# A change to a kernel

A Trainium2 kernel in Tile for eight cores. Each change is traced through the code before it is run; then its result is given, and at the end why.

## The inputs

From the reference program:

~~~python
D_MODEL = 1024
BATCH = 1
SEQ = 512
DEPTH = 1
N_META = 16
D_FF = 2816
EPS = 1e-6
FOURIER_GROUPS = 8
FOURIER_GROUP_DIM = 64
D_FOURIER = FOURIER_GROUPS * FOURIER_GROUP_DIM
D_SCONV = 512
SCONV_WIDTH = 3
DN_HEADS = 4
DN_HEAD_DIM = 128
D_DN = DN_HEADS * DN_HEAD_DIM
DN_CONV_WIDTH = 3
CHUNK = 64
N_BRANCH = 3
PROJ_SIZES = (D_FOURIER, 3 * D_SCONV, 3 * D_DN, D_DN, 2 * DN_HEADS, 2 * DN_HEADS, N_BRANCH * D_MODEL)
D_IN_PROJ = D_FOURIER + 3 * D_SCONV + 3 * D_DN + D_DN + 4 * DN_HEADS + N_BRANCH * D_MODEL
kernel_name = "hybrid_fourier_shortconv_gdn_encoder"
_drawn_inputs = setup_float32
def setup_float32(seed: int = 0) -> dict:
    key = jax.random.key(0)
    ks = jax.random.split(key, 20)
    f32 = jnp.float32
    def dense(k, shape, fan_in):
        return jax.random.normal(k, shape, f32) * fan_in ** -0.5
    x = jax.random.normal(ks[0], (BATCH, SEQ, D_MODEL), f32)
    meta_tokens = jax.random.normal(ks[1], (N_META, D_MODEL), f32)
    norm_gains = 1.0 + 0.05 * jax.random.normal(ks[2], (DEPTH, 6, D_MODEL), f32)
    ffn1_wi = dense(ks[3], (DEPTH, D_MODEL, 2 * D_FF), D_MODEL)
    ffn1_wo = dense(ks[4], (DEPTH, D_FF, D_MODEL), D_FF)
    ffn2_wi = dense(ks[5], (DEPTH, D_MODEL, 2 * D_FF), D_MODEL)
    ffn2_wo = dense(ks[6], (DEPTH, D_FF, D_MODEL), D_FF)
    w_in = dense(ks[7], (DEPTH, D_MODEL, D_IN_PROJ), D_MODEL)
    sconv_w = dense(ks[8], (DEPTH, SCONV_WIDTH, D_SCONV), SCONV_WIDTH)
    dn_conv_w = dense(ks[9], (DEPTH, DN_CONV_WIDTH, 3 * D_DN), DN_CONV_WIDTH)
    dn_A_log = jnp.log(jax.random.uniform(ks[10], (DEPTH, 2, DN_HEADS), f32, 1.0, 16.0))
    dt = jnp.exp(jax.random.uniform(ks[11], (DEPTH, 2, DN_HEADS), f32,
                                    math.log(1e-3), math.log(1e-1)))
    dn_dt_bias = dt + jnp.log(-jnp.expm1(-dt))
    dn_norm = 1.0 + 0.05 * jax.random.normal(ks[12], (DEPTH, DN_HEAD_DIM), f32)
    w_fourier = dense(ks[13], (DEPTH, D_FOURIER, D_MODEL), D_FOURIER)
    w_sconv_out = dense(ks[14], (DEPTH, D_SCONV, D_MODEL), D_SCONV)
    w_dn_out = dense(ks[15], (DEPTH, D_DN, D_MODEL), D_DN)
    w_out = dense(ks[16], (DEPTH, D_MODEL, D_MODEL), D_MODEL)
    return {"x": x, "meta_tokens": meta_tokens, "norm_gains": norm_gains,
            "ffn1_wi": ffn1_wi, "ffn1_wo": ffn1_wo, "ffn2_wi": ffn2_wi, "ffn2_wo": ffn2_wo,
            "w_in": w_in, "sconv_w": sconv_w, "dn_conv_w": dn_conv_w, "dn_A_log": dn_A_log,
            "dn_dt_bias": dn_dt_bias, "dn_norm": dn_norm, "w_fourier": w_fourier,
            "w_sconv_out": w_sconv_out, "w_dn_out": w_dn_out, "w_out": w_out}
def setup_float32(seed=0):
    import zlib
    import numpy as np
    out = dict(_drawn_inputs(seed))
    spreads = {}
    factors = {'dn_norm': 3.975}
    for name, (base, spread) in spreads.items():
        noise = np.random.default_rng([zlib.crc32(name.encode()), seed]).standard_normal(out[name].shape)
        drawn = base * np.exp(spread * noise) if base else spread * noise
        out[name] = __import__('jax').numpy.asarray(drawn.astype(out[name].dtype))
    for name, factor in factors.items():
        out[name] = (out[name] * factor).astype(out[name].dtype)
    return out
def setup_inputs():
    return {k: jnp.asarray(v).astype(jnp.bfloat16) for k, v in setup_float32(0).items()}
~~~

## The kernel

This version passes the check below. Parts that the changes do not touch are left out, as marked.

~~~python
import numpy as np
import ml_dtypes
import concourse.bass as bass
from concourse import mybir
BF = mybir.dt.bfloat16
F32 = mybir.dt.float32
ALU = mybir.AluOpType
ACT = mybir.ActivationFunctionType
G = [list(range(8))]
EPS = 1e-6
C = 88
NCH = 6
T = 528
def input_shard_spec():
    ax = ("core_a", "core_b", "hbm")
    return {"ffn1_wo": (None, ax, None), "ffn2_wo": (None, ax, None)}
def _consts():
    cb = np.zeros((128, 128 + 128 + 8 * C + 128 + C), np.float32)
    cb[0:C, 256 + 8 * C + 128:] = 1 - np.eye(C)
    cb[:, 0:128] = np.eye(128)
    cb[:, 128:256] = 1.0
    c = np.arange(C)[:, None]
# ... lines 23 to 57 left out
def kernel(tc, ins, outs):
# ... lines 59 to 68 left out
    with tc.sbuf_pool(name="w", bufs=1) as wp:
        def load(shape, src, name, dtype=BF, eng=None):
            t = wp.tile(shape, dtype, name=name)
            (eng or nc.sync).dma_start(out=t[:], in_=src)
            return t
        def gate(dma, after):
            if after is not None:
                tc.add_manual_dep(dma.ins, after.ins.name, mybir.DependencyInfo(mybir.DependencyClass.Sync, mybir.DependencyReason.DATA), reason="dma order")
        tab = {"cur": None, "acts": []}
        def nosync(ins_, on):
            tc.add_manual_dep(ins_, on, mybir.DependencyInfo(mybir.DependencyClass.NoSync, mybir.DependencyReason.SCHED_ONLY), reason="table order")
        def table(name):
            p = nc.scalar.preload_act_table_set(name)
            if tab["cur"] is not None:
                nosync(p.ins, tab["cur"])
            for a_ in tab["acts"]:
                nosync(p.ins, a_)
            tab["cur"], tab["acts"] = p.ins.name, []
            return p
        def act_(**kw):
            i_ = nc.scalar.activation(**kw)
            if kw["func"] in (ACT.Ln, ACT.Exp, ACT.Silu, ACT.Tanh):
                nosync(i_.ins, tab["cur"])
                tab["acts"].append(i_.ins.name)
            return i_
        wz = wp.tile([128, 512], BF, name="wz")
        nc.vector.memset(wz[:], 0.0)
        def warm(dst, n, rhs=None, after=None):
            rhs = wz[:] if rhs is None else rhs
            for _ in range(n):
                m_ = nc.tensor.matmul(dst[:, 0:rhs.shape[-1]], lhsT=wz[:, 0:128], rhs=rhs, start=True, stop=True)
                if after is not None:
                    nosync(m_.ins, after)
                after = m_.ins.name
            return after
        LNEXP, EXPTANH, SILU = "natural_log_exp_and_others", "exp_and_others", "silu_and_others"
        stg = wp.tile([48, 128], BF, name="stg")
# ... lines 106 to 111 left out
        for i in range(5):
            n = 128 if i < 4 else 16
            t_ = xp.tile([n, 1024], BF, name=f"x{i}")
# ... lines 115 to 118 left out
        def load_wi(w, nm, after=None):
            a = wp.tile([128, 8, 352], BF, name=nm + "a", tag="wia")
            b = wp.tile([128, 8, 352], BF, name=nm + "b", tag="wib")
            wr = w[0].rearrange("(k p) f -> p k f", p=128)
            for t_, o_ in ((a, 0), (b, 2816)):
                for kk in range(2):
                    gate(nc.sync.dma_start(out=t_[:, 4 * kk:4 * kk + 4, :], in_=wr[:, 4 * kk:4 * kk + 4, bass.ds(pid * 352 + o_, 352)]), after)
            return a, b
        def load_wo(w, nm, after=None):
            t = wp.tile([128, 3, 1024], BF, name=nm, tag="wo_")
            gate(nc.sync.dma_start(out=t[:, 0:2, :], in_=w[0, 0:256, :].rearrange("(k p) d -> p k d", p=128)), after)
            gate(nc.sync.dma_start(out=t[0:96, 2, :], in_=w[0, 256:352, :]), after)
            return t
        w1a, w1b = load_wi(ins["ffn1_wi"], "w1")
        w1o = load_wo(ins["ffn1_wo"], "w1o")
        stg2 = wp.tile([16, 128], BF, name="stg2")
# ... lines 135 to 141 left out
        adt = wp.tile([C, 2], BF, name="adt")
# ... lines 143 to 146 left out
        xown = xp.tile([66, 1024], BF, name="xown")
# ... lines 148 to 150 left out
        cb = wp.tile([128, cb_np.shape[1]], BF, name="cb")
        nc.sync.dma_start(out=cb[:, 256:], in_=cb_d[:, 256:])
        wm = wp.tile([128, 8, 9 * 128], BF, name="wm")
# ... lines 154 to 159 left out
        def load_cols(o, n, src, after=None):
            sl = wr[:, :, src:src + n] if isinstance(src, int) else wr[:, :, bass.ds(src, n)]
            gate(nc.sync.dma_start(out=wm[:, :, o:o + n], in_=sl), after)
# ... lines 163 to 165 left out
        g5 = wp.tile([128, 4, 128], BF, name="g5")
        for hf in range(2):
            nc.sync.dma_start(out=g5[64 * hf:64 * hf + 64].rearrange("p e f -> p (e f)"), in_=ins["norm_gains"][0, 5, 512 * hf:512 * hf + 512].partition_broadcast(64))
        dft = wp.tile([128, 5, 512], BF, name="dft")
        wfs = wp.tile([128, 8, 1024], BF, name="wfs")
        wdn = wp.tile([128, 4, 1024], BF, name="wdn")
        wout = wp.tile([128, 8, 1024], BF, name="wout")
        def late_loads(after):
            for t_, src in ((dft[:], dft_d[:, :].rearrange("(k p) f -> p k f", p=128)),
                            (wdn[:], ins["w_dn_out"][0].rearrange("(k p) d -> p k d", p=128)),
                            (wfs[:, 0:4], ins["w_fourier"][0].rearrange("(k p) d -> p k d", p=128)),
                            (wfs[:, 4:8], ins["w_sconv_out"][0].rearrange("(k p) d -> p k d", p=128)),
                            (wout[:, 0:4], ins["w_out"][0, 0:512].rearrange("(k p) d -> p k d", p=128)),
                            (wout[:, 4:8], ins["w_out"][0, 512:1024].rearrange("(k p) d -> p k d", p=128))):
                gate(nc.sync.dma_start(out=t_, in_=src), after)
        gcol = wp.tile([128, 48], F32, name="gcol")
        gc2 = wp.tile([128, 16], F32, name="gc2")
        epsc = wp.tile([128, 1], F32, name="epsc")
        nc.gpsimd.memset(epsc[:], EPS)
        h_own = wp.tile([128, 8, 66], F32, name="h_own")
        hgp = wp.tile([128, 8, 66], BF, name="hgp")
        sh = wp.tile([128, 66], F32, name="sh")
        hnp = [wp.tile([128, 4 * 66], BF, name=f"hnp{i}") for i in range(2)]
        hgt = [wp.tile([128, 32 * 66], BF, name=f"hgt{i}") for i in range(2)]
        snp = [wp.tile([128, 16 * 66], BF, name=f"snp{i}") for i in range(4)]
        rcp = [wp.tile([128, 16 * 66], BF, name=f"rcp{i}") for i in range(4)]
        def H4(i, W):
            return hgt[i][:, 0:32 * W].rearrange("p (r d t) -> p r d t", r=8, t=W)
        def gain(i):
            return gcol[:, 8 * i:8 * i + 8]
        def bank(ps, tag, dtype=F32):
            return ps.tile([128, 512 if dtype == F32 else 1024], dtype, name=tag + ("b" if dtype == BF else ""), tag=tag)
        rrow = wp.tile([128, 8, 66], BF, name="rrow")
# ... lines 199 to 202 left out
        with tc.sbuf_pool(name="s0", bufs=2) as sp:
            pwz = px1.tile([128, 512], F32, name="pwz", tag="x1")
            lw = warm(pwz, 7)
            pt = px1.tile([128, 64], BF, name="ptg", tag="x0")
# ... lines 207 to 209 left out
            ssq = sp.tile([128, 5], F32, name="ssq", bufs=1)
            nc.gpsimd.memset(ssq[:], 1.0)
            for i in range(5):
                src = xt[i]
                n = 128 if i < 4 else 16
                px = ps.tile([128, 8, 128], BF, name="px", tag="pp")
# ... lines 216 to 231 left out
            for i in range(5):
                n = 128 if i < 4 else 16
                junk = sp.tile([128, 1024], BF, name="junk")
                if i == 2:
                    sq2 = sp.tile([128, 1024], BF, name="sq2", bufs=1)
# ... lines 237 to 240 left out
            rs = sp.tile([128, 5], F32, name="rs", bufs=1)
            act_(out=rs[:], in_=ssq[:], func=ACT.Ln, scale=1.0 / 1024, bias=epsc[:])
            rsb = sp.tile([128, 5], BF, name="rsb", bufs=1)
            act_(out=rsb[:], in_=rs[:], func=ACT.Exp, scale=-0.5)
            table(SILU)
        def row0():
            prr = [px1.tile([128, 512], F32, name="prr", tag=f"x{i}") for i in range(2)]
            for i in range(5):
                n = 128 if i < 4 else 16
                nc.tensor.matmul(prr[i // 4][:, 128 * (i % 4):128 * (i % 4) + n], lhsT=rsb[0:n, i:i + 1].to_broadcast([n, 128]), rhs=ident[0:n, 0:n], start=True, stop=True)
            nc.vector.tensor_copy(rrow[:, :, 0:64], prr[0][:].rearrange("p (s t) -> p s t", t=64))
            nc.vector.tensor_copy(rrow[:, :, 64:66], prr[1][:, 0:16].rearrange("p (r j) -> p r j", j=2))
        def ffn(ps, wa, wb, wo, W, rrow, order, pre, mid, consume):
            H = 4 * W
            with tc.sbuf_pool(name="sf", bufs=2) as sp, tc.collective(replica_groups=G, shared_outs=[t[:] for t in rcp], sems=4) as cc:
                act = sp.tile([128, 3, 2 * H], BF, name="act", bufs=1)
                for m in range(3):
                    M = 128 if m < 2 else 96
                    pa = [ps.tile([128, 512], F32, name="pa", tag="pp") for _ in range(2)]
                    pb = [ps.tile([128, 512], F32, name="pb", tag="pp") for _ in range(2)]
# ... lines 261 to 267 left out
                    for hh in range(2):
                        sa = sp.tile([128, H], BF, name="sa")
                        ao = act[0:M, m, H * hh:H * hh + H]
                        if rrow is not None:
                            rr = rrow[0:M, 4 * hh:4 * hh + 4, :].rearrange("p s t -> p (s t)")
                            ta = sp.tile([128, H], F32, name="ta")
                            tb = sp.tile([128, H], BF, name="tb")
# ... lines 275 to 284 left out
                for i, d in enumerate(order):
                    e = i // 2
                    py = [ps.tile([128, 512], F32, name="py", tag="pp") for _ in range(2)]
                    for k in range(3):
                        K = 128 if k < 2 else 96
# ... lines 290 to 302 left out
        def rc4(e, W):
            return rcp[e][:, 0:16 * W].rearrange("p (r d t) -> p r (d t)", d=2, t=W)
        def prep_h(ps, sp, tag, W, gi):
            sq = sp.tile([128, 8, 66], BF, name="sqh")
            nc.scalar.activation(out=sq[:, :, 0:W], in_=h_own[:, :, 0:W], func=ACT.Square)
            pr = ps if tag is None else bank(ps, tag)
            for d in range(8):
                nc.tensor.matmul(pr[:, 0:W], lhsT=ones, rhs=sq[:, d, 0:W], start=(d == 0), stop=(d == 7))
            nc.scalar.copy(out=sh[:, 0:W], in_=pr[:, 0:W])
            nc.gpsimd.tensor_tensor(out=hgp[:, :, 0:W], in0=h_own[:, :, 0:W], in1=gain(gi).unsqueeze(2).to_broadcast([128, 8, W]), op=ALU.mult)
        def norm_pair(ps, sp, piece, tags, W, gi, gn, mul, sq_scale):
            t = sp.tile([128, 8, 66], F32, name="t")
            tg = sp.tile([128, 8, 66], BF, name="tg")
            S = []
            sqs = {}
            def stats(e, after):
                for i in range(3):
                    for d in range(2):
                        mm = nc.tensor.matmul(S[i][:, 0:W], lhsT=ones, rhs=sqs[e][:, i, d, 0:W], start=(e == 0 and d == 0), stop=(e == 3 and d == 1))
                        nosync(mm.ins, after)
                        S_last[0] = mm.ins.name
            S_last = [None]
            def step(e):
# ... lines 326 to 329 left out
                sq = sp.tile([128, 3, 2, 66], BF, name="sq", bufs=3)
# ... lines 331 to 340 left out
            def finish(pw):
                warm(pw, 11, after=S_last[0])
                r = sp.tile([128, 66], F32, name="r")
                rb = sp.tile([128, 66], BF, name="rb")
                a = sp.tile([128, 66], F32, name="a")
                r2 = sp.tile([128, 66], F32, name="r2")
                r2b = sp.tile([128, 66], BF, name="r2b")
# ... lines 348 to 351 left out
                a2 = sp.tile([128, 66], F32, name="a2")
# ... lines 353 to 361 left out
                u = sp.tile([128, 8, 66], BF, name="u", tag="sqh")
# ... lines 363 to 380 left out
        dg = wp.tile([128, 12, 128], BF, name="dg")
# ... lines 382 to 384 left out
        def mid1():
            pt2 = px1.tile([128, 16], BF, name="pt2", tag="x0")
            nc.tensor.transpose(pt2[:], stg2[:], ident[0:16, 0:16])
            nc.vector.tensor_copy(gc2[:], pt2[:])
            po = px1.tile([128, 8, 66], BF, name="po", tag="x1")
            for d in range(8):
                nc.tensor.transpose(po[:, d, :], xown[:, 128 * d:128 * (d + 1)], ident[0:66, 0:66])
            nc.vector.tensor_copy(h_own[:], po[:])
            prep_h(px1, sp1, "x0", 66, 2)
        def piece1(e):
            p = px1.tile([128, 512], F32, name="py1", tag=f"x{e}") if e < 2 else ps.tile([128, 512], F32, name="py1", tag="pp")
            for R in range(8):
                mm = nc.tensor.matmul(p[:, 0:132], lhsT=ident, rhs=rc4(e, 66)[:, R, :], start=(R == 0), stop=(R == 7))
            lastp[0] = mm
            return p[:, 0:132].rearrange("p (d t) -> p d t", d=2), mm
        S1 = []
        step1, finish1 = norm_pair(None, sp1, piece1, S1, 66, 1, 2, 0.5, 1.0)
        def consume1(e):
            if e == 0:
                S1.extend(ps.tile([128, 512], F32, name="S", tag="pp") for _ in range(3))
            step1(e)
            if e == 3:
                for c3 in cols[-3:]:
                    load_cols(*c3, after=lastp[0])
        lastp = [None]
        ffn(ps, w1a, w1b, w1o, 66, rrow, list(range(8)), row0, mid1, consume1)
        finish1(px1.tile([128, 512], F32, name="pwz", tag="x0"))
        cw = wp.tile([128, 3, 3], F32, name="cw")
# ... lines 413 to 426 left out
        yz, yzr = [t_[:, 0:1024].rearrange("p (s b t) -> p s b t", s=8, t=64) for t_ in (snp[0], rcp[0])]
        zsn = wp.tile([128, 8, 64], BF, name="zsn")
        zrc = wp.tile([128, 8, 64], BF, name="zrc")
        nc.gpsimd.memset(zsn[0:64], 0.0)
        osn = wp.tile([128, 8, 64], BF, name="osn")
        orc = wp.tile([128, 8, 64], BF, name="orc")
        NM = [(0, 128), (128, 128), (256, 128), (384, 128), (512, 16)]
        U = slice(64, 128)
        def s3(ap):
            return ap.rearrange("p (s t) -> p s t", t=64)
        def w4(ap):
            return ap.rearrange("p (s t) -> p s t", s=4)
        def vw(p, n=66):
            return p[:, 0:4 * n].rearrange("p (s t) -> p s t", t=n)
        def cc_(t, n):
            return t[:, C * n:C * n + C]
        def ch(t, n):
            return t[n // 3][:, (n % 3) * C:(n % 3) * C + C]
        def tok3(ap):
            return ap.rearrange("p (n c) -> p n c", c=C)
        def msk(j):
            return cb[0:C, 256 + j * C:256 + (j + 1) * C].unsqueeze(1).to_broadcast([C, 3, C])
# ... lines 449 to 451 left out
        with tc.sbuf_pool(name="sm", bufs=1) as sp, tc.psum_pool(name="psm", bufs=1) as ps, tc.manual_schedule(engines={mybir.EngineType.PE}):
            mm_ = nc.tensor.matmul
            def pptile(dtype=F32):
                return ps.tile([128, 512 if dtype == F32 else 1024], dtype, name="pp" if dtype == F32 else "ppb", tag="pp", bufs=4)
            def t3(tag):
                return tok3(bank(ps, tag)[0:C, 0:264])
            fq = []
            def fill(us, idle=True):
                while us > 0 and (fq or idle):
                    if fq:
                        try:
                            us -= next(fq[0])
                        except StopIteration:
                            fq.pop(0)
                    else:
                        warm(pptile(), 1, rhs=wz[:, 0:264])
                        us -= 0.14
            V = {}
            first_mm = []
            def need(*key):
                while key not in V and fq:
                    fill(0.01)
            def g_proj(col, done, n=66):
                pp = [pptile(), pptile()]
                for k_ in range(8):
                    for hh in range(2):
                        m = mm_(pp[hh][:, 0:4 * n], lhsT=wm[:, k_, col:col + 128], rhs=H4(k_ // 4, 66)[:, 4 * hh:4 * hh + 4, k_ % 4, 0:n], start=(k_ == 0), stop=(k_ == 7))
                        if not first_mm:
                            first_mm.append(m)
                        yield 0.14
                done(pp)
            def run(g):
                for _ in g:
                    pass
            def seq(fns, out, pp, rows=slice(0, 128)):
                for hh in range(2):
                    v = vw(pp[hh])[rows]
                    fns[hh](out=w4(out[:, 16 + 256 * hh:272 + 256 * hh]), in_=v[:, :, 0:64])
                    fns[hh](out=w4(out[:, 8 * hh:8 * hh + 8]), in_=v[:, :, 64:66])
            def xs_tile(j):
                xs = sp.tile([128, T + 2], BF, name=f"xs{j}")
                nc.gpsimd.memset(xs[:, 0:1], 0.0)
                nc.gpsimd.memset(xs[:, T + 1:T + 2], 0.0)
                return xs
            def evac(j):
                def f(pp):
                    xs = xs_tile(j)
                    xf = sp.tile([128, T], BF, name=f"xf{j}")
                    xb = sp.tile([128, T], BF, name="xb")
                    seq((nc.scalar.copy, nc.vector.tensor_copy if j == 0 else nc.scalar.copy), xf[:], pp)
                    if j == 0:
                        nc.gpsimd.tensor_scalar(out=xb[:], in0=xf[:, ::-1], scalar1=fb, scalar2=None, op0=ALU.mult)
                    else:
                        nc.scalar.activation(out=xb[:], in_=xf[:, ::-1], func=ACT.Copy, scale=fb)
                    V["xs op", j] = nc.vector.scalar_tensor_tensor(out=xs[:, 1:T + 1], in0=xf[:], scalar=ff, in1=xb[:], op0=ALU.mult, op1=ALU.add)
                    V["xs", j] = xs
                return f
            def g_conv(j, tags=None):
                xs = V["xs", j]
                sv = sp.tile([128, T], BF, name=f"sv{j}")
                for hh in range(2):
# ... lines 513 to 517 left out
                    th = sp.tile([128, 264], F32, name="th", bufs=2)
# ... lines 519 to 521 left out
                if j == 0:
                    sq = sp.tile([128, T], BF, name="sqq", bufs=2)
                    nc.scalar.activation(out=sq[:], in_=sv[:], func=ACT.Square)
                    V["sq", 0] = sq
            def g_ssq(j, nm, eng):
                sv = V["sv", j]
                sq = V.get(("sq", j))
                if sq is None:
                    sq = sp.tile([128, T], BF, name="sqq", bufs=2)
# ... lines 531 to 536 left out
                vv = sp.tile([C, NCH], F32, name="vv" + nm)
                nc.vector.tensor_scalar(out=vv[:], in0=pss, scalar1=4 * EPS, scalar2=None, op0=ALU.add)
                V["vv", nm] = vv
            def rnorm(vv, nm, eng=nc.gpsimd):
                sh_ = list(vv.shape)
                rn = sp.tile(sh_, F32, name="rn" + nm)
                iy = sp.tile(sh_, mybir.dt.int32, name="iy" + nm)
                nc.vector.tensor_scalar(out=iy[:], in0=vv[:].bitcast(mybir.dt.int32), scalar1=1, scalar2=None, op0=ALU.logical_shift_right)
                nc.vector.tensor_scalar(out=rn[:].bitcast(mybir.dt.int32), in0=iy[:], scalar1=-1.0, scalar2=float(0x5f3759df), op0=ALU.mult, op1=ALU.add)
                hv = sp.tile(sh_, F32, name="hv" + nm)
                eng.tensor_scalar(out=hv[:], in0=vv[:], scalar1=-0.5, scalar2=None, op0=ALU.mult)
                ty = sp.tile(sh_, F32, name="ty" + nm)
                for _ in range(2):
                    eng.tensor_tensor(out=ty[:], in0=rn[:], in1=rn[:], op=ALU.mult)
                    eng.tensor_tensor(out=ty[:], in0=ty[:], in1=hv[:], op=ALU.mult)
                    if eng is nc.vector:
                        eng.scalar_tensor_tensor(out=rn[:], in0=ty[:], scalar=1.5, in1=rn[:], op0=ALU.add, op1=ALU.mult)
                    else:
                        eng.tensor_scalar(out=ty[:], in0=ty[:], scalar1=1.5, scalar2=None, op0=ALU.add)
                        eng.tensor_tensor(out=rn[:], in0=ty[:], in1=rn[:], op=ALU.mult)
                return rn
            def ab_done(pp):
                V["ab"] = pp
# ... lines 560 to 564 left out
            abf = sp.tile([48, T], BF, name="abf")
            pcb = sp.tile([48, 2], BF, name="pcb")
# ... lines 567 to 574 left out
            zr = sp.tile([128, 512], BF, name="zr")
            for hh in range(2):
                nc.scalar.copy(out=w4(zr[U, 256 * hh:256 * hh + 256]), in_=vw(pp[hh])[U, :, 0:64])
            def k_done(pp):
                xs = xs_tile(1)
                tmp = sp.tile([128, T], BF, name="tmp")
                tm2 = sp.tile([128, T], BF, name="tm2")
                for hh in range(2):
                    f_, r_ = vw(pp[hh]), vw(pp[1 - hh])
                    for o_, i_ in ((tmp[:, 16 + 256 * hh:272 + 256 * hh], f_[:, :, 0:64]), (tmp[:, 8 * hh:8 * hh + 8], f_[:, :, 64:66])):
                        nc.scalar.activation(out=w4(o_), in_=i_, func=ACT.Copy, scale=ff)
                    for o_, i_ in ((tm2[:, 256 * hh:256 * hh + 256], r_[:, ::-1, 63::-1]), (tm2[:, 512 + 8 * hh:520 + 8 * hh], r_[:, ::-1, 65:63:-1])):
                        nc.vector.tensor_scalar(out=w4(o_), in0=i_, scalar1=fb, scalar2=None, op0=ALU.mult)
                nc.vector.tensor_tensor(out=xs[:, 1:T + 1], in0=tmp[:], in1=tm2[:], op=ALU.add)
                V["xs", 1] = xs
# ... lines 590 to 595 left out
            adf = sp.tile([C, 2], F32, name="adf")
            nc.vector.tensor_copy(adf[:, 1:2], adt[:, 1:2])
            act_(out=adf[:, 0:1], in_=adt[:, 0:1], func=ACT.Exp)
            xa = sp.tile([C, NCH], F32, name="xa")
            nc.vector.tensor_scalar(out=xa[:], in0=plc[:, :, 1], scalar1=adf[:, 1:2], scalar2=None, op0=ALU.add)
            ea = sp.tile([C, NCH], F32, name="ea")
            nc.scalar.activation(out=ea[:], in_=xa[:], func=ACT.Abs)
            act_(out=ea[:], in_=ea[:], func=ACT.Exp, scale=-1.0)
            act_(out=ea[:], in_=ea[:], func=ACT.Ln, bias=1.0)
            beta = sp.tile([C, NCH], F32, name="beta")
            act_(out=beta[:], in_=plc[:, :, 0], func=ACT.Exp, scale=-1.0)
            table(EXPTANH)
            gg = sp.tile([C, NCH], F32, name="gg")
            nc.vector.scalar_tensor_tensor(out=gg[:], in0=xa[:], scalar=0.0, in1=ea[:], op0=ALU.max, op1=ALU.add)
            nc.vector.tensor_scalar(out=gg[:], in0=gg[:], scalar1=adf[:, 0:1], scalar2=-1.0, op0=ALU.mult, op1=ALU.mult)
            nc.vector.tensor_scalar(out=beta[:], in0=beta[:], scalar1=1.0, scalar2=None, op0=ALU.add)
            nc.vector.reciprocal(beta[:], beta[:])
            dbeta = sp.tile([C, NCH, C], BF, name="dbeta", tag="sqq", bufs=2)
# ... lines 614 to 619 left out
            gc = sp.tile([128, 2, NCH], F32, name="gc")
            ngc = sp.tile([C, NCH], F32, name="ngc")
            nc.vector.tensor_scalar(out=ngc[:], in0=pgc[0:C, 0, :], scalar1=-1.0, scalar2=None, op0=ALU.mult)
            nc.vector.tensor_copy(gc[0:C, 0, :], pgc[0:C, 0, :])
            nc.vector.tensor_copy(gc[:, 1, :], pgc[:, 1, :])
            fill(0.5)
            prow = [bank(ps, "s0"), bank(ps, "s1")]
            ET = sp.tile([C, NCH, C], F32, name="ET")
# ... lines 628 to 633 left out
            ETb = sp.tile([C, NCH, C], F32, name="ETb")
            for hh in range(2):
                mm_(prb[hh][0:C, 0:264], lhsT=offd, rhs=dbeta[:, 3 * hh:3 * hh + 3, :], start=True, stop=True)
            for hh in range(2):
                e_ = slice(3 * hh, 3 * hh + 3)
                V["ETb", hh] = nc.vector.tensor_tensor(out=ETb[:, e_, :], in0=tok3(prb[hh][0:C, 0:264]), in1=ET[:, e_, :], op=ALU.mult)
            fill(0.5)
            run(g_ssq(1, "k", nc.vector))
            vk = V["vv", "k"]
            rk2 = sp.tile([C, NCH], F32, name="rk2")
            nc.vector.reciprocal(rk2[:], vk[:])
            pgm = [bank(ps, "s0"), bank(ps, "s1")]
            MT = sp.tile([C, NCH, C], BF, name="MT")
            AT = sp.tile([C, NCH, C], BF, name="AT")
# ... lines 648 to 651 left out
            with tc.high_priority(2000):
                for hh in range(2):
# ... lines 654 to 657 left out
                    Tt[hh] = sp.tile([C, 3, C], BF, name=f"Tt{hh}", bufs=2)
                    V["Tt", hh] = nc.vector.tensor_tensor(out=Tt[hh][:], in0=AT[:, q_], in1=msk(0), op=ALU.mult)
            for j in (0, 2):
                if ("xs op", j) in V:
                    nosync(V["xs op", j].ins, V["Tt", 1].ins.name)
            kbv = sp.tile([C, NCH, 256], BF, name="kbv")
            kd = sp.tile([C, NCH, 128], BF, name="kd")
# ... lines 665 to 667 left out
            kt = sp.tile([C, NCH, 128], BF, name="kt")
            nc.scalar.copy(out=kt[:].rearrange("p a b -> p (a b)"), in_=pk[0:C, 0:768])
            egl = sp.tile([128, NCH], F32, name="egl")
            act_(out=egl[:], in_=gc[:, 1, :], func=ACT.Exp)
            beg = sp.tile([C, NCH], F32, name="beg")
            act_(out=beg[:], in_=gc[0:C, 0, :], func=ACT.Exp)
            ecb = sp.tile([C, NCH], BF, name="ecb")
            act_(out=ecb[:], in_=gc[0:C, 0, :], func=ACT.Exp)
            nc.vector.scalar_tensor_tensor(out=beg[:], in0=beg[:], scalar=-1.0, in1=beta[:], op0=ALU.mult, op1=ALU.mult)
            kds = sp.tile([C, NCH], F32, name="kds")
            nc.vector.tensor_tensor(out=kds[:], in0=gc[0:C, 1, :], in1=gc[0:C, 0, :], op=ALU.subtract)
            act_(out=kds[:], in_=kds[:], func=ACT.Exp)
            def bcol(t):
                return t[:].unsqueeze(2).to_broadcast([C, NCH, 128])
            nc.gpsimd.tensor_tensor(out=kbv[:, :, 0:128], in0=kt[:], in1=bcol(beg), op=ALU.mult)
            nc.vector.tensor_tensor(out=kds[:], in0=kds[:], in1=rk2[:], op=ALU.mult)
            bv = sp.tile([C, NCH], F32, name="bv")
            nc.gpsimd.tensor_tensor(out=kd[:], in0=kt[:], in1=bcol(kds), op=ALU.mult)
            ETr = sp.tile([C, NCH, C], F32, name="ETr")
            nc.gpsimd.tensor_tensor(out=ETr[:], in0=ET[:], in1=rk2[:].unsqueeze(2).to_broadcast([C, NCH, C]), op=ALU.mult)
            egr = sp.tile([128, T], BF, name="egr")
            rqr = sp.tile([128, T], BF, name="rqr")
            qd = sp.tile([128, T], BF, name="qd")
            aT = sp.tile([C, NCH, C], BF, name="aT")
            Bs = sp.tile([128, T], BF, name="Bs")
            PQ = sp.tile([128, 5, 128], BF, name="PQ")
            rqb = sp.tile([C, NCH], BF, name="rqb")
            def g_egr():
                prw = [pptile(), pptile()]
                for n in range(NCH):
                    mm_(ch(prw, n), lhsT=ecb[:, n:n + 1].to_broadcast([C, 128]), rhs=idC, start=True, stop=True)
                    yield 0.05
                for hh in range(2):
                    nc.scalar.copy(out=egr[:, 264 * hh:264 * hh + 264], in_=prw[hh][:, 0:264])
            def g_q1():
                run_ = g_ssq(0, "q", nc.gpsimd)
                yield from run_
                rq = rnorm(V["vv", "q"], "q")
                nc.vector.tensor_scalar(out=rqb[:], in0=rq[:], scalar1=128.0 ** -0.5, scalar2=None, op0=ALU.mult)
            def g_q():
                q = V["sv", 0]
                nc.gpsimd.tensor_tensor(out=qd[:], in0=q[:], in1=egr[:], op=ALU.mult)
                pat = [pptile(), pptile()]
                for n in range(NCH):
                    mm_(ch(pat, n)[0:C], lhsT=cc_(k, n), rhs=cc_(q, n), start=True, stop=True)
                    yield 0.07
                for hh in range(2):
                    e_ = slice(3 * hh, 3 * hh + 3)
                    V["q",] = nc.vector.tensor_tensor(out=aT[:, e_, :], in0=tok3(pat[hh][0:C, 0:264]), in1=ETr[:, e_, :], op=ALU.mult)
            def g_v():
                v = V["sv", 2]
                rk = rnorm(vk, "k")
                nc.vector.tensor_tensor(out=bv[:], in0=rk[:], in1=vk[:], op=ALU.mult)
                nc.vector.scalar_tensor_tensor(out=bv[:], in0=bv[:], scalar=0.5, in1=beta[:], op0=ALU.mult, op1=ALU.mult)
                pkv = pptile(BF)
                for n in range(NCH):
                    nc.tensor.transpose(pkv[0:C, 128 * n:128 * n + 128], cc_(v, n), ident)
                    yield 0.07
                for n in range(NCH):
                    nc.scalar.activation(out=kbv[:, n, 128:256], in_=pkv[0:C, 128 * n:128 * n + 128], func=ACT.Copy, scale=bv[:, n:n + 1])
                V["v",] = True
            def g_z():
                thz = sp.tile([128, 512], F32, name="thz")
                act_(out=thz[U], in_=zr[U], func=ACT.Tanh, scale=0.5)
                zo = nc.vector.scalar_tensor_tensor(out=zsn[U], in0=s3(thz[U]), scalar=1.0, in1=s3(zr[U]), op0=ALU.add, op1=ALU.mult)
                nosync(zo.ins, V["Tt", 1].ins.name)
                V["z",] = True
                yield 0.0
            def g_rq():
                prq = [pptile(), pptile()]
                for n in range(NCH):
                    mm_(ch(prq, n), lhsT=rqb[:, n:n + 1].to_broadcast([C, 128]), rhs=idC, start=True, stop=True)
                    yield 0.07
                for hh in range(2):
                    nc.scalar.copy(out=rqr[:, 264 * hh:264 * hh + 264], in_=prq[hh][:, 0:264])
                V["rq",] = True
            def b_done(pp):
                seq((nc.scalar.copy, nc.vector.tensor_copy), Bs, pp)
            chh = sp.tile([128, T + 2], BF, name="chh")
            nc.gpsimd.memset(chh[U, 0:1], 0.0)
            nc.gpsimd.memset(chh[U, T + 1:T + 2], 0.0)
            def c_done(pp):
                hs = sp.tile([128, T], BF, name="hs", tag="tmp")
                seq((nc.scalar.copy, nc.scalar.copy), hs[U], pp, U)
                for hh in range(2):
                    vC = vw(pp[hh])[0:64]
                    for a_, n_, i_ in ((16 + 256 * hh, 256, vC[:, :, 0:64]), (8 * hh, 8, vC[:, :, 64:66])):
                        nc.vector.tensor_tensor(out=w4(chh[U, 1 + a_:1 + a_ + n_]), in0=i_, in1=w4(hs[U, a_:a_ + n_]), op=ALU.mult)
            def g_pq():
                Bp = sp.tile([64, 288], BF, name="Bp")
                Bm = sp.tile([64, 264], BF, name="Bm")
                nc.gpsimd.memset(Bp[:, 265:288], 0.0)
                nc.vector.tensor_copy(Bp[:, 0:265:264], Bs[0:64, 0:265:264])
                nc.vector.tensor_tensor(out=Bp[:, 1:264], in0=Bs[0:64, 1:264], in1=Bs[0:64, 527:264:-1], op=ALU.add)
                nc.vector.tensor_tensor(out=Bm[:, 0:263], in0=Bs[0:64, 1:264], in1=Bs[0:64, 527:264:-1], op=ALU.subtract)
                yield 0.0
# ... lines 764 to 772 left out
                for u in range(2):
                    for t0, t1, n in ((0, 4, 128), (4, 5, 39)):
                        nc.scalar.activation(out=PQ[0:n, t0:t1, 64 * u:64 * u + 64], in_=pq2[0:n, 64 * t0:64 * t1].rearrange("p (t f) -> p t f", f=64), func=ACT.Copy, scale=pc[0:n, 4 + u:5 + u])
            def a2a(i_, dst, src):
                V["cc"].remote_dma_broadcast_einops(dst, src, remote_sem=V["cc"].sems[i_], rearrange="R p S f -> S p R f")
            def got(i_, t_):
                V["cc"].wait_inc(V["cc"].sems[i_], 16, acquire=[t_[:]])
            def g_s():
                pyS = pptile()
                for o2 in range(3):
                    mm_(pyS[:], lhsT=dg[U, 9 + o2, :], rhs=chh[U, 16 + o2:528 + o2], start=(o2 == 0), stop=(o2 == 2))
                    yield 0.27
                for u in range(2):
                    q_ = slice(64 * u, 64 * u + 64)
                    V["so", u] = nc.vector.tensor_tensor(out=yz[q_, :, 1, :], in0=s3(pyS[q_, :]), in1=s3(Bs[U, 16:528]), op=ALU.mult)
                    V["yz", u] = True
                    if "osn" in V:
                        nosync(V["so", u].ins, V["osn"])
            def g_dft():
                pyF = pptile()
                for t in range(5):
                    n = 128 if t < 4 else 39
                    mm_(pyF[:], lhsT=PQ[0:n, t, :], rhs=dft[0:n, t, :], start=(t == 0), stop=(t == 4))
                    yield 0.27
                nc.scalar.copy(out=yz[:, :, 0, :], in_=s3(pyF[:]))
            def g_gate(b):
                def done(pg):
                    for hh in range(2):
                        ge = sp.tile([128, 256], F32, name="ge", tag="th", bufs=2)
                        act_(out=w4(ge[:]), in_=vw(pg[hh], 64), func=ACT.Tanh, scale=0.5)
                        nc.gpsimd.tensor_scalar(out=gas[b][:, 4 * hh:4 * hh + 4, :], in0=w4(ge[:]), scalar1=1.0, scalar2=0.5, op0=ALU.add, op1=ALU.mult)
                    V["g", b] = True
                yield from g_proj(768 + 128 * b, done, 64)
            def g_sh():
                sq = sp.tile([128, 8, 66], BF, name="sqh")
                nc.scalar.activation(out=sq[:, :, 0:64], in_=h_own[:, :, 0:64], func=ACT.Square)
                pr = pptile()
                for d in range(8):
                    mm_(pr[:, 0:64], lhsT=ones, rhs=sq[:, d, 0:64], start=(d == 0), stop=(d == 7))
                    yield 0.05
                nc.scalar.copy(out=sh[:, 0:64], in_=pr[:, 0:64])
                nc.gpsimd.tensor_tensor(out=hgp[:, :, 0:64], in0=h_own[:, :, 0:64], in1=gain(4).unsqueeze(2).to_broadcast([128, 8, 64]), op=ALU.mult)
            class late:
                def __init__(self, f):
                    self.f, self.g = f, None
                def __next__(self):
                    self.g = self.g or self.f()
                    return next(self.g)
            def g_mix(first, n_, *rest):
                for _ in range(n_):
                    yield next(first)
                for r_ in rest:
                    yield from r_()
                yield from first
            fq += [g_proj(512, b_done), late(g_egr), late(lambda: g_conv(0)), late(lambda: g_conv(2)), late(g_pq), g_mix(g_gate(0), 8, g_q1, g_v), late(g_q), late(g_z), late(g_rq), g_proj(640, c_done), late(g_dft), g_gate(1), late(g_s), g_gate(2), late(g_sh)]
            fill(2.6)
            cc_ctx = tc.collective(replica_groups=G, shared_outs=[t_[:] for t_ in rcp] + [orc[:], zrc[:]], sems=6)
            V["cc"] = cc_ctx.__enter__()
            for j in range(7):
                pxs, Xs, Tn = [None, None], [None, None], [None, None]
                with tc.high_priority(2000):
                    if j > 0:
                        for hh in range(2):
# ... lines 836 to 838 left out
                            Xs[hh] = sp.tile([C, 3, C], BF, name=f"X{hh}", bufs=2)
                            nc.vector.tensor_tensor(out=Xs[hh][:], in0=pxs[hh], in1=msk(j), op=ALU.mult)
                if j > 0:
                    fill(0.55)
                with tc.high_priority(2000):
                    for hh in range(2):
                        if j < 6:
# ... lines 846 to 848 left out
                            Tm[hh] = sp.tile([C, 3, C], BF, name=f"Tm{hh}", bufs=2)
                            (nc.scalar.copy if hh else nc.vector.tensor_copy)(out=Tm[hh][:], in_=pz)
                        if j > 0:
# ... lines 852 to 854 left out
                            Tn[hh] = sp.tile([C, 3, C], BF, name=f"Tt{hh}", bufs=2)
                            nc.scalar.copy(out=Tn[hh][:], in_=pq)
                            Tt[hh] = Tn[hh]
                if j < 6:
                    fill(0.55)
            wu = sp.tile([C, NCH, 256], BF, name="wu")
            GT = sp.tile([128, NCH, C], BF, name="GT", tag="AT")
            nA = sp.tile([128, NCH, 128], BF, name="nA")
            ob = sp.tile([128, T], BF, name="ob", tag="MT")
            of = sp.tile([128, 512], BF, name="of")
            os_ = osn[:].rearrange("p s t -> p (s t)")
            def pga(n):
                pg = bank(ps, f"r{(n + 1) % 2}")
                if n < NCH - 1:
                    mm_(pg[:, 128:256], lhsT=wu[:, n, 0:128], rhs=kd[:, n, :], start=True, stop=True)
                mm_(pg[:, 0:C], lhsT=wu[:, n, 0:128], rhs=aT[:, n, :], start=True, stop=True)
                if n < NCH - 1:
                    nc.scalar.copy(out=nA[:, n, :], in_=pg[:, 128:256])
                nc.vector.tensor_tensor(out=GT[:, n, :], in0=cc_(qd, n), in1=pg[:, 0:C], op=ALU.add)
            S = None
            sent = set()
            def flush():
                for b in (0, 1, 2):
                    if ("g", b) in V and b not in sent:
                        sent.add(b)
                        a2a(1 + b, gar[b], gas[b])
                if ("yz", 1) in V and "yz" not in sent:
                    sent.add("yz")
                    a2a(0, rcp[0][:, 0:1024].rearrange("p (a f) -> p a f", a=8), snp[0][:, 0:1024].rearrange("p (a f) -> p a f", a=8))
            need("v")
            with tc.high_priority(2000):
                for i, t_ in enumerate(("r0", "r1", "s0")):
# ... lines 887 to 889 left out
                    (nc.vector.tensor_copy if i == 1 else nc.scalar.copy)(out=wu[:, 2 * i:2 * i + 2, :].rearrange("p n f -> p (n f)"), in_=pw[0:C, 0:512])
            need("q")
            fill(0.3)
            with tc.high_priority(2000):
                pga(1)
            po = [pptile(), pptile(), None]
            for n in range(NCH):
                u_ = wu[:, n, 128:256]
                with tc.high_priority(2000):
                    if n < NCH - 1:
# ... lines 900 to 903 left out
                        S2 = sp.tile([128, 128], BF, name="S", bufs=3)
                        if n > 0:
                            nc.vector.scalar_tensor_tensor(out=S2[:], in0=S[:], scalar=egl[:, n:n + 1], in1=pS[:, 0:128], op0=ALU.mult, op1=ALU.add)
                        else:
                            nc.vector.tensor_copy(S2[:], pS[:, 0:128])
# ... lines 909 to 915 left out
                    S = S2
                    if n + 2 < NCH:
                        pga(n + 2)
                    if n == 1:
                        need("z")
                        a2a(5, zrc[:], zsn[:])
                    if n == 3:
                        need("rq")
                        nc.vector.tensor_tensor(out=ob[:, 0:264], in0=po[0][:, 0:264], in1=rqr[:, 0:264], op=ALU.mult)
                        nc.vector.tensor_scalar(out=of[:, 0:248], in0=ob[:, 16:264], scalar1=ff, scalar2=None, op0=ALU.mult)
# ... lines 926 to 928 left out
                if n < NCH - 1:
                    fill(0.3)
            with tc.high_priority(2000):
                nc.vector.tensor_tensor(out=ob[:, 440:528], in0=po[2][:, 0:C], in1=rqr[:, 440:528], op=ALU.mult)
                for a_, b_ in ((72, 248), (0, 72)):
                    nc.vector.scalar_tensor_tensor(out=os_[:, a_:b_], in0=ob[:, 511 - a_:511 - b_:-1], scalar=fb, in1=of[:, a_:b_], op0=ALU.mult, op1=ALU.add)
                for a_, b_ in ((248, 424), (424, 512)):
                    oo = nc.vector.scalar_tensor_tensor(out=os_[:, a_:b_], in0=ob[:, a_ + 16:b_ + 16], scalar=ff, in1=of[:, a_:b_], op0=ALU.mult, op1=ALU.add)
            V["osn"] = oo.ins.name
            for u in range(2):
                if ("so", u) in V:
                    nosync(V["so", u].ins, V["osn"])
            a2a(4, orc[:], osn[:])
            need("yz", 1)
            flush()
            got(5, zrc)
            got(4, orc)
            zs = sp.tile([128, 4, 64], BF, name="zs")
            nw = gc2[:, 9:10]
            nc.vector.tensor_scalar(out=zs[0:64], in0=zrc[U, 0:4, :], scalar1=nw[0:64], scalar2=0.5, op0=ALU.mult, op1=ALU.mult)
            nc.vector.tensor_scalar(out=zs[U], in0=zrc[U, 4:8, :], scalar1=nw[U], scalar2=0.5, op0=ALU.mult, op1=ALU.mult)
            fill(1.6)
            flush()
            with tc.high_priority(2000):
                od = sp.tile([128, 4, 64], F32, name="od", tag="xs2")
                nc.vector.tensor_tensor(out=od[:], in0=orc[:, 0:4, :], in1=orc[:, 4:8, :], op=ALU.add)
                osq = sp.tile([128, 256], BF, name="osq")
                nc.scalar.activation(out=osq[:], in_=od[:].rearrange("p h t -> p (h t)"), func=ACT.Square)
                nc.vector.tensor_tensor(out=od[:], in0=od[:], in1=zs[:], op=ALU.mult)
                pn = bank(ps, "s1")
                for h_ in range(4):
                    mm_(pn[0:64, h_:h_ + 1], lhsT=osq[:, 64 * h_:64 * h_ + 64], rhs=ones[:, 0:1], start=True, stop=True)
                vo = sp.tile([64, 4], F32, name="vo")
                nc.vector.tensor_scalar(out=vo[:], in0=pn[0:64, 0:4], scalar1=1.0 / 128, scalar2=EPS, op0=ALU.mult, op1=ALU.add)
                ro = rnorm(vo, "o", nc.vector)
                rob = sp.tile([64, 4], BF, name="rob")
                nc.vector.tensor_copy(rob[:], ro[:])
            fill(2.0)
            with tc.high_priority(2000):
# ... lines 968 to 970 left out
                og = sp.tile([128, 4, 64], BF, name="og")
                nc.vector.tensor_tensor(out=og[:], in0=od[:], in1=pr_[:, 0:256].rearrange("p (h t) -> p h t", t=64), op=ALU.mult)
            flush()
            got(0, rcp[0])
            fs_ = sp.tile([128, 4, 2, 64], BF, name="fs_", tag="xs1")
            nc.vector.tensor_tensor(out=fs_[:], in0=yzr[:, 0::2], in1=yzr[:, 1::2], op=ALU.add)
            fill(100.0, False)
            flush()
            got(1, rcp[1])
            got(2, rcp[2])
            got(3, rcp[3])
            cc_ctx.__exit__(None, None, None)
            mg = sp.tile([128, 8, 64], BF, name="mg", tag="qd")
            m1 = sp.tile([128, 8, 64], BF, name="m1", tag="thz")
            m2 = sp.tile([128, 8, 64], BF, name="m2", tag="ETb")
            pFS = [[pptile() for c_ in range(2)] for u in range(2)]
            pDs = [bank(ps, f"r{u}") for u in range(2)]
            def m4(ap):
                return ap[:, 0:256].rearrange("p (d t) -> p d t", t=64)
            ybs, prev = [], []
            def line(op):
                if prev:
                    nosync(op.ins, prev[-1])
                prev.append(op.ins.name)
            for u in range(2):
# ... lines 996 to 1003 left out
                for o_, c_ in ((m1, 0), (m2, 1)):
                    yb = sp.tile([128, 256], BF, name="yb", bufs=4)
                    ybs.append(nc.scalar.copy(out=yb[:], in_=pFS[u][c_][:, 0:256]))
                    line(nc.vector.tensor_tensor(out=o_[:, q_], in0=m4(yb), in1=gar[c_][:, q_], op=ALU.mult))
                line(nc.vector.tensor_tensor(out=m1[:, q_], in0=m1[:, q_], in1=m2[:, q_], op=ALU.add))
            for u in range(2):
                q_ = slice(4 * u, 4 * u + 4)
                m3 = sp.tile([128, 4, 64], BF, name="m3", bufs=2)
                line(nc.vector.tensor_tensor(out=m3[:], in0=m4(pDs[u]), in1=gar[2][:, q_], op=ALU.mult))
                line(nc.vector.tensor_tensor(out=mg[:, q_], in0=m1[:, q_], in1=m3[:], op=ALU.add))
            nosync(table(LNEXP).ins, ybs[-1].ins.name)
            pMs = [pptile(), pptile(), bank(ps, "s0"), bank(ps, "s1")]
            last = []
# ... lines 1017 to 1022 left out
            def pieceM(e):
                return pMs[e][:, 0:128].rearrange("p (d t) -> p d t", d=2), last[4 + e]
# ... lines 1025 to 1029 left out
        with tc.sbuf_pool(name="sn2", bufs=1) as sp:
            hT = sp.tile([128, 512], F32, name="hT")
# ... lines 1032 to 1035 left out
            def mid2():
                phT = px2.tile([128, 512], F32, name="phT", tag="x0")
                hc = sp.tile([128, 4, 2, 64], F32, name="hc")
                nc.gpsimd.tensor_copy(hc[:], h_own[:, :, 0:64].rearrange("p (u e) t -> p e u t", u=2))
                for e in range(4):
                    nc.tensor.matmul(phT[:, 128 * e:128 * e + 128], lhsT=hc[:, e].rearrange("p u t -> p (u t)"), rhs=pm[:, 128:256], start=True, stop=True)
                nc.scalar.copy(out=hT[:], in_=phT[:])
            ss = sp.tile([128, 4], F32, name="ss")
            tt = sp.tile([128, 512], F32, name="tt")
            lastT = [None]
            def consume2(e):
                pT = px2.tile([128, 512], F32, name="pT", tag=f"x{e % 2}")
                for R in range(8):
                    lastT[0] = nc.tensor.matmul(pT[:, 0:128], lhsT=rc4(e, 64)[:, R, :], rhs=ident, start=(R == 0), stop=(R == 7))
                jk = sp.tile([128, 128], BF, name="jk", bufs=2)
                nc.scalar.activation(out=jk[:], in_=pT[:, 0:128], func=ACT.Square, accum_out=ss[:, e:e + 1])
                nc.vector.scalar_tensor_tensor(out=tt[:, 128 * e:128 * e + 128], in0=pT[:, 0:128], scalar=0.5, in1=g5[:, e, :], op0=ALU.mult, op1=ALU.mult)
            ffn(ps, w2a, w2b, w2o, 64, None, [0, 4, 1, 5, 2, 6, 3, 7], lambda: None, mid2, consume2)
            if True:
                pss = ps.tile([128, 512], F32, name="pss", tag="pp")
                for e in range(4):
                    mm = nc.tensor.matmul(pss[:, 0:1], lhsT=pm[:, 0:128], rhs=ss[:, e:e + 1], start=(e == 0), stop=(e == 3))
                    nosync(mm.ins, lastT[0].ins.name)
                r = sp.tile([128, 1], F32, name="rf")
                act_(out=r[:], in_=pss[:, 0:1], func=ACT.Ln, scale=1.0 / 1024, bias=epsc[:])
                act_(out=r[:], in_=r[:], func=ACT.Exp, scale=-0.5)
                fs = [sp.tile([128, 256], BF, name=f"fs{i}") for i in range(2)]
                fr = [sp.tile([128, 8, 256], BF, name=f"fr{i}") for i in range(2)]
# ... lines 1064 to 1077 left out
~~~

## The check

Each version is built for the chip and then run in the instruction-level simulator with its race detector on. The run must end, and the outputs must be finite and agree with the reference within bounds. A version can fail by a data race, a semaphore race, a deadlock, NaN or inf, wrong values, a read of memory that it has not written, or a refusal by the build. The simulator fills memory that was never written with NaN and refuses most reads of bytes that still belong to an earlier tile. Tile gives a tile its slot at its first write; tiles of one tag take their slots in the order in which the code first writes them, while other ready work may be reordered; a deadlock over slots is found when the kernel is built.

## Change 1, to the kernel above

~~~diff
--- before.py
+++ after.py
@@ -685,6 +685,8 @@
             nc.gpsimd.tensor_tensor(out=kd[:], in0=kt[:], in1=bcol(kds), op=ALU.mult)
             ETr = sp.tile([C, NCH, C], F32, name="ETr")
             nc.gpsimd.tensor_tensor(out=ETr[:], in0=ET[:], in1=rk2[:].unsqueeze(2).to_broadcast([C, NCH, C]), op=ALU.mult)
+            nwh = sp.tile([128, 1], F32, name="nwh")
+            nc.gpsimd.tensor_scalar(out=nwh[:], in0=gc2[:, 9:10], scalar1=0.5, scalar2=None, op0=ALU.mult)
             egr = sp.tile([128, T], BF, name="egr")
             rqr = sp.tile([128, T], BF, name="rqr")
             qd = sp.tile([128, T], BF, name="qd")
@@ -786,8 +788,6 @@
                     q_ = slice(64 * u, 64 * u + 64)
                     V["so", u] = nc.vector.tensor_tensor(out=yz[q_, :, 1, :], in0=s3(pyS[q_, :]), in1=s3(Bs[U, 16:528]), op=ALU.mult)
                     V["yz", u] = True
-                    if "osn" in V:
-                        nosync(V["so", u].ins, V["osn"])
             def g_dft():
                 pyF = pptile()
                 for t in range(5):
@@ -934,24 +934,21 @@
                     nc.vector.scalar_tensor_tensor(out=os_[:, a_:b_], in0=ob[:, 511 - a_:511 - b_:-1], scalar=fb, in1=of[:, a_:b_], op0=ALU.mult, op1=ALU.add)
                 for a_, b_ in ((248, 424), (424, 512)):
                     oo = nc.vector.scalar_tensor_tensor(out=os_[:, a_:b_], in0=ob[:, a_ + 16:b_ + 16], scalar=ff, in1=of[:, a_:b_], op0=ALU.mult, op1=ALU.add)
-            V["osn"] = oo.ins.name
-            for u in range(2):
-                if ("so", u) in V:
-                    nosync(V["so", u].ins, V["osn"])
             a2a(4, orc[:], osn[:])
             need("yz", 1)
             flush()
             got(5, zrc)
             got(4, orc)
             zs = sp.tile([128, 4, 64], BF, name="zs")
-            nw = gc2[:, 9:10]
-            nc.vector.tensor_scalar(out=zs[0:64], in0=zrc[U, 0:4, :], scalar1=nw[0:64], scalar2=0.5, op0=ALU.mult, op1=ALU.mult)
-            nc.vector.tensor_scalar(out=zs[U], in0=zrc[U, 4:8, :], scalar1=nw[U], scalar2=0.5, op0=ALU.mult, op1=ALU.mult)
+            nc.scalar.activation(out=zs[0:64], in_=zrc[U, 0:4, :], func=ACT.Copy, scale=nwh[0:64])
+            nc.scalar.activation(out=zs[U], in_=zrc[U, 4:8, :], func=ACT.Copy, scale=nwh[U])
             fill(1.6)
             flush()
             with tc.high_priority(2000):
                 od = sp.tile([128, 4, 64], F32, name="od", tag="xs2")
-                nc.vector.tensor_tensor(out=od[:], in0=orc[:, 0:4, :], in1=orc[:, 4:8, :], op=ALU.add)
+                oo = nc.vector.tensor_tensor(out=od[:], in0=orc[:, 0:4, :], in1=orc[:, 4:8, :], op=ALU.add)
+                for u in range(2):
+                    nosync(V["so", u].ins, oo.ins.name)
                 osq = sp.tile([128, 256], BF, name="osq")
                 nc.scalar.activation(out=osq[:], in_=od[:].rearrange("p h t -> p (h t)"), func=ACT.Square)
                 nc.vector.tensor_tensor(out=od[:], in0=od[:], in1=zs[:], op=ALU.mult)
~~~

### Trace

1. The diff, hunk by hunk.
   - Hunk 1 adds `nwh`, an SBUF tile [128, 1] in F32 of 4 bytes per partition. A GpSimd `tensor_scalar` writes it from `gc2[:, 9:10]` times 0.5.
   - Hunk 2 drops the NoSync edge in `g_s` that put `V["so", u]` behind `V["osn"]`.
   - Hunk 3 drops the second half of that edge and the name `V["osn"]`.
   - Hunk 3 also moves both `zs` writes from VectorE to ScalarE, with `func=ACT.Copy` and `scale=nwh[...]`.
   - Finally it binds `oo` to the add into `od` and places both `so` multiplies behind it. Semaphores 0, 4 and 5 of the collective and the PSUM tag `pp` (4 slots) are indirectly involved.

2. `nwh`: who writes what it reads? `nc.vector.tensor_copy(gc2[:], pt2[:])` in `mid1` fills all 16 columns on 128 partitions. `mid1` is passed to `ffn`, whose lines are partly left out, but the earlier `zs` code read the same column 9, and `nwh` is traced after that `ffn` call. The new GpSimd op has SBUF source and destination, so the PSUM ban does not apply. Its neighbours on GpSimd are the `ETr` multiply before it and the two `chh` memsets after it; none shares its bytes. The tile has its own name, hence its own tag, and is written before either `zs` read. This closes.

3. `zs` by value. Before: `zrc * nw * 0.5`, per partition. Now: `Copy(scale * in)` with scale `0.5 * nw` in fp32. The factor 0.5 is exact, so the product agrees up to bf16 rounding. Shapes: `zrc[U, 0:4, :]` is [64, 4, 64] and `zs[0:64]` is [64, 4, 64]; the second call pairs `zrc[U, 4:8, :]` with `zs[U]`. Together all 128 partitions are written.

4. Is the new ScalarE operand legal? The Trainium skill's ScalarE page allows scale as a per-partition pointer operand applied before the function, and lists copy among the cheap functions present in every table set. So the omission of `act_` and its table edge does no harm. The first call reads partitions 64 to 127, takes its scale from 0 to 63 and writes 0 to 63. The removed VectorE form had the same offset between input, scalar and output. The skill does not state a same-partition requirement for ScalarE's scale. `nwh[0:64]` has 64 rows, matching the 64 channels, so each lane takes the same gain as before. No fault follows from these lines.

5. Who orders `zs` now? Its input follows `got(5, zrc)`, which acquires `zrc` before both calls in the code. The reader `in0=od[:], in1=zs[:]` is on VectorE, and the tracked dependence crosses from ScalarE. `zs` needs only semaphore 5, whose send `a2a(5, zrc[:], zsn[:])` is written at n == 1, long before. ScalarE cannot be held there by something that itself needs `zs`.

6. Do both keys exist at the new `nosync(V["so", u].ins, oo.ins.name)`, which has lost its guard? `need("yz", 1)` fills until `V["yz", 1]` is set. In `g_s` the trips are u = 0, setting `so,0` and `yz,0`, then u = 1, setting `so,1` and `yz,1`. Both keys are set before `need` returns, and the loop comes later. No missing key.

7. Question: do the removed edges carry data safety? They are of class NoSync and join VectorE instructions only. `so` writes `yz[q_, :, 1, :]` in `snp[0]`; `osn` writes go to another tile. `a2a(0)` reads `snp[0]` and stays tied to `so` by the tracked read after write. No access loses its ordering.

8. Question: does the new edge close a ring? The chain is `a2a(0)` after `so`, `so` after the `od` add, the `od` add after `got(4, orc)`, that after every core's `a2a(4, orc[:], osn[:])`.
   - `a2a(4)` needs `osn`, which comes from `ob`, `of` and the `po` tiles. None reads `yz` or `rcp[0]`.
   - `a2a(4)` is written before `need("yz", 1)` and the flush shown there, so the printed order sends it before `a2a(0)`.
   - `got(4)` is written after `a2a(0)`. With an enforced order between that send and that wait, the ring would close. No printed line makes such an edge: they name different semaphores and different tiles, and ready work may be moved ahead.
   - `got(0, rcp[0])` is written after the `od` work, so nothing before `od` waits for semaphore 0.
   This leaves a residual doubt about the collective's own ordering, not a demonstrated cycle.

9. Slots of `pp`. `pyS` is now kept until `so`, hence until the `od` add. PE keeps its written order, so can PE stall before something that `od` needs? `od` needs `osn`, whose last PE sources are the matmuls into `po`.
   - Were `g_s` drained after the chunk loop, `pyS` would follow the `po` tiles and could not hold them up.
   - The known costs ahead of it support that: 2.24 + 0.30 + 2.24 + 0.42 + 0.42 + 0.42 + 2.24 + 1.35 + 2.24 is 11.87, plus at least the convolutions, `g_pq` and `g_q1`. The fills offer 2.6 + 6.6 + 0.3 + 1.5 = 11.0, plus whatever `need` draws.
   - After `pyS`, `fill(1.6)` draws from `g_gate(2)`, which takes two tiles: 1 + 2 = 3 of 4 slots. Its tiles are freed by ScalarE.
   - PE then reaches `pn`, which follows `osq` and so `od`. The `od` add needs none of these later PE instructions.
   No slot ring appears.

10. The `od` tile has tag `xs2`. Its earlier user is read by `g_conv(2)`, partly left out but queued ahead of `g_s`; `need("yz", 1)` drains it first. `so` reads `Bs` and `pyS`, neither reused by `od`. The bank of `pyS` is not handed on before `so` reads it, because that read is a tracked accessor.

11. Does a forward edge, from an instruction already traced to a later one, break an order? `a2a(0)` is traced between `so` and `oo`, and follows `so` through its data. The printed instructions still admit an order: `a2a(4)`, `got(4)`, `od` add, `so`, `a2a(0)`, `got(0)`. Across cores the same order holds, since the first send needs nothing from the last one.

12. Weighing. Values, producers, keys and slots all close. The riskiest new access is the late `so` write into `yz` ahead of `a2a(0)`. Its data order is closed by the tracked read of `snp[0]`, and its progress by `a2a(4, orc[:], osn[:])` depending on nothing from `so`. The leading remaining risk is a deadlock if the send and `got(4)` are held in written order; next is a builder rule on the ScalarE scale's partitions. The forecast is a pass.

Verdict before the run: it passes the check (chance of passing: 70 in 100).

### Result

The version deadlocked.

~~~text
concourse.bass_interp.DeadlockException: Deadlock detected!
Core 0, ins I-1618, InstTensorTensor from kernel.py::789 deadlocked waiting for instruction I-1644, InstTensorTensor from kernel.py::949 to start in instruction I-1618
Core 0, ins I-1619, InstTensorTensor from kernel.py::789 deadlocked waiting for instruction I-1618, InstTensorTensor from kernel.py::789 to start in instruction I-1619
Core 0, ins I-1619, InstTensorTensor from kernel.py::789 deadlocked waiting for instruction I-1644, InstTensorTensor from kernel.py::949 to start in instruction I-1619
Core 0, ins I-1625, InstRemoteDMABroadcastHostgenTriggerAnt from kernel.py::779 deadlocked waiting for instruction I-1618, InstTensorTensor from kernel.py::789 to complete in instruction I-1625
Core 0, ins I-1625, InstRemoteDMABroadcastHostgenTriggerAnt from kernel.py::779 deadlocked waiting for instruction I-1619, InstTensorTensor from kernel.py::789 to complete in instruction I-1625
Core 0, ins I-1626, InstRemoteWaitInc from kernel.py::781 deadlocked waiting for instruction I-1625, InstRemoteDMABroadcastHostgenTriggerAnt from kernel.py::779 to start in instruction I-1626
Core 0, ins I-1627, InstRemoteWaitInc from kernel.py::781 deadlocked waiting for instruction I-1626, InstRemoteWaitInc from kernel.py::781 to start in instruction I-1627
Core 0, ins I-1629, InstActivation from kernel.py::943 deadlocked waiting for instruction I-1626, InstRemoteWaitInc from kernel.py::781 to complete in instruction I-1629
Core 0, ins I-1630, InstActivation from kernel.py::944 deadlocked waiting for instruction I-1626, InstRemoteWaitInc from kernel.py::781 to complete in instruction I-1630
Core 0
~~~

## Trying a fix

The message, cut after its last "Core 0", closes a ring on core 0. The two `so` multiplies (I-1618, I-1619) wait for the `od` add (I-1644). The send on semaphore 0 (I-1625) waits for both. `got(5, zrc)` (I-1626) waits for that send to start, and `got(4, orc)` (I-1627) for I-1626 to start. The add reads `orc`, which I-1627 acquires. The change's `nosync(V["so", u].ins, oo.ins.name)` set this off; step 8 saw the ring but rejected the enforced order. The repair must announce the two counts ahead of the send. Moving both `got` calls right behind `a2a(4, orc[:], osn[:])` does so and keeps the new placement of `so`; these two declared waits do not themselves hold the sends written after them in this collective, which touch neither `zrc` nor `orc`. No other printed `got` has this ring.

~~~diff
--- before.py
+++ after.py
@@ -936,8 +936,8 @@
                     oo = nc.vector.scalar_tensor_tensor(out=os_[:, a_:b_], in0=ob[:, a_ + 16:b_ + 16], scalar=ff, in1=of[:, a_:b_], op0=ALU.mult, op1=ALU.add)
             a2a(4, orc[:], osn[:])
+            got(5, zrc)
+            got(4, orc)
             need("yz", 1)
             flush()
-            got(5, zrc)
-            got(4, orc)
             zs = sp.tile([128, 4, 64], BF, name="zs")
             nc.scalar.activation(out=zs[0:64], in_=zrc[U, 0:4, :], func=ACT.Copy, scale=nwh[0:64])
~~~

The order becomes sends 5 and 4, both waits declared, `od` add, `so`, send 0. Sends 5 and 4 use nothing from `so`, so every core can reach the add. `pyS` holds one of four `pp` slots, the third gate two more, and `od` needs neither. Remaining risks are a hidden second fault in the ScalarE `zs` reads, whose scale starts in another partition, and an unseen order of queued sends. A pass is likely. Chance of passing: 84 in 100.

The patched version passed the check.

The run confirms the ring and its cure in the check; the patched version was not run on a chip. "The message ... closes a ring" goes a little too far: its printed lines stop short of the link from the `od` add (I-1644) to I-1627, which is read from the code. "The repair must announce the two counts ahead of the send" asks too much: this ring needs only `got(4, orc)` ahead of `a2a(0, ...)`. Moving `got(4, orc)` alone was not run. The edge and the ScalarE `zs` writes stay, and no order is added between engines.

## Why change 1 failed

The deciding rule comes from the message: a wait declaration keeps its place behind the send written before it in the same collective, even when the two name different semaphores and different tiles. Before the change, the same send stood before the same waits, but `so` hung on the last write of `osn`, which needs neither wait.

On a chip. The build stops while the instructions are being ordered, so no program exists and nothing reaches a chip.

The trace in hindsight. Step 8 drew the ring and then dismissed it: "No printed line makes such an edge: they name different semaphores and different tiles, and ready work may be moved ahead." It assumed that a wait declaration may pass a send of the same collective written before it. The message shows that it may not.

Step 11 built its order on the same assumption, putting `got(4)` before `a2a(0)` although `need("yz", 1)`, `flush()`, `got(5, zrc)`, `got(4, orc)` are written the other way. Step 5's "`zs` needs only semaphore 5" omits that the declaration of that wait itself stood behind `a2a(0)`. Step 12 names the right risk, but its claim that the progress of the late `so` write is closed by `a2a(4, orc[:], osn[:])` "depending on nothing from `so`" is false: `so` also needed `got(4, orc)` to be placed, which stood behind the send that needs `so`.

The printed code showed the danger: the old edge ended at the last write of `osn`, written before both waits, while the new one ends at a reader of `orc`, after `got(4, orc)`, and the send needing `so` lay between. The sums in step 9, 11.87 and 11.0, recount correctly and do not bear on the ring.

To carry over. When a scheduling edge is moved to a later target, check whether that target needs a `wait_inc` written after a send that depends on the held instruction. In this build the declaration stays behind the send, so the edge closes a ring even with different semaphores.
